# A change to a kernel

A Trainium2 kernel in raw Bass. Each change is traced through the code before it is run; then its result is given, and at the end why.

## The inputs

From the reference program:

~~~python
D_MODEL = 1024
BATCH = 1
SEQ = 256
DEPTH = 2
DEC_BATCH = 8
DEC_SEQ = 1
PAST_LEN = 2048
PAGE_SIZE = 128
D_MIX = 2 * D_MODEL
GROUP_W = D_MIX // 4
SSD_HEAD_DIM = 64
SSD_HEADS = GROUP_W // SSD_HEAD_DIM
SSD_GROUPS = 2
SSD_HPG = SSD_HEADS // SSD_GROUPS
SSD_STATE = 128
CONV_W = 4
SSD_CONV_CH = GROUP_W + 2 * SSD_GROUPS * SSD_STATE
ML_HEADS = 4
ML_HEAD_DIM = GROUP_W // ML_HEADS
MLA_HEADS = 4
MLA_NOPE = 128
MLA_ROPE = 64
MLA_V = GROUP_W // MLA_HEADS
Q_RANK = 3 * D_MODEL // 8
KV_RANK = D_MODEL // 4
ROPE_BASE = 10000.0
X_HEADS = 4
X_HEAD_DIM = GROUP_W // X_HEADS
MEM_LEN = 256
CHUNK = 128
Q_BLOCK = 128
EPS = 1e-6
IN_SIZES = (D_MIX, SSD_CONV_CH, SSD_HEADS, GROUP_W, ML_HEADS, ML_HEADS, GROUP_W, Q_RANK, KV_RANK, MLA_ROPE, GROUP_W)
D_IN = sum(IN_SIZES)
kernel_name = 'hymba_ssd_mlstm_mla_memory_decoder_step'
~~~

The reference program's inputs, by name, type and shape:

~~~text
x_prompt: float32 [1, 256, 1024]
x_sample: float32 [8, 1, 1024]
mem_prompt: float32 [1, 256, 1024]
cache_mla_latent: float32 [2, 160, 128, 256]
cache_mla_krope: float32 [2, 160, 128, 64]
cache_mem_k: float32 [2, 8, 256, 4, 128]
cache_mem_v: float32 [2, 8, 256, 4, 128]
state_ssm: float32 [2, 8, 8, 64, 128]
state_ssm_conv: float32 [2, 8, 3, 1024]
state_mlstm_C: float32 [2, 8, 4, 128, 128]
state_mlstm_n: float32 [2, 8, 4, 128]
state_mlstm_m: float32 [2, 8, 4]
state_mlstm_conv: float32 [2, 8, 3, 512]
page_table: int32 [8, 16]
norm_g: float32 [2, 1024]
w_in: float32 [2, 1024, 5328]
conv_a_w: float32 [2, 4, 1024]
conv_a_b: float32 [2, 1024]
dt_bias: float32 [2, 8]
a_log: float32 [2, 8]
d_skip: float32 [2, 8]
ssd_norm_g: float32 [2, 512]
conv_b_w: float32 [2, 4, 512]
conv_b_b: float32 [2, 512]
w_mq: float32 [2, 4, 128, 128]
w_mk: float32 [2, 4, 128, 128]
w_mv: float32 [2, 4, 128, 128]
b_i: float32 [2, 4]
b_f: float32 [2, 4]
ml_norm_g: float32 [2, 512]
q_norm_g: float32 [2, 384]
kv_norm_g: float32 [2, 256]
w_uq: float32 [2, 384, 4, 192]
w_uk: float32 [2, 256, 4, 128]
w_uv: float32 [2, 256, 4, 128]
qn_nope_g: float32 [2, 128]
qn_rope_g: float32 [2, 64]
kn_nope_g: float32 [2, 128]
kn_rope_g: float32 [2, 64]
mem_norm_g: float32 [2, 1024]
w_mem_k: float32 [2, 1024, 512]
w_mem_v: float32 [2, 1024, 512]
xk_norm_g: float32 [2, 128]
xq_norm_g: float32 [2, 128]
w_out: float32 [2, 2048, 1024]
final_norm_g: float32 [1024]
~~~

## The kernel

This version passes the check below. Parts that the changes do not touch are left out, as marked.

~~~python
import math
from contextlib import ExitStack
import numpy as np
import concourse.bass as bass
from concourse import mybir
from concourse.alu_op_type import AluOpType as ALU
F32 = mybir.dt.float32
ACT = mybir.ActivationFunctionType
LN_EXP = "natural_log_exp_and_others"
AXX = mybir.AxisListType.X
P = 128
DEPTH, D_MODEL, SEQ, NB = 2, 1024, 256, 8
T = SEQ + NB
KT = D_MODEL // P
HEADS = 4
SSD_HEADS, SSD_W = 8, 64
ROPE = 64
Q_TILES, KV_TILES = 3, 2
PAGES, PAGE, POOL = 16, 128, 160
# ... lines 20 to 26 left out
IN_TILES = 43
CT = 12
# ... lines 29 to 31 left out
FIRST_TILES = 23
LATER_TILES = (23, *range(34, 43), *range(24, 34))
TILE_ORDER = (*range(FIRST_TILES), *LATER_TILES)
FILL_BANK = 7
C_NORM, C_CW, C_CB, C_SSD, C_ML, C_Q, C_KV = 0, 8, 56, 68, 72, 76, 79
C_QNN, C_QNR, C_KNN, C_KNR, C_MEM, C_XK, C_XQ, C_D = 81, 82, 83, 84, 85, 93, 94, 95
C_FIN, C_DTB, C_ALOG, C_BI, C_BF, C_M0, C_N0, C_ST = 99, 107, 108, 109, 110, 111, 119, 151
N_PAR = C_ST + CT * 3 * NB
K_ID, K_ONE, K_EPS, K_MASK, K_TRI, K_ROT, K_COS, K_SIN, K_SEL, K_EXP = (
    0, 128, 392, 393, 777, 1161, 1225, 1489, 1753, 2777)
N_CST = 3289
SLOT = 2048
# ... lines 44 to 49 left out
RING_IN = (*range(12), *range(17, 22), 12, 13, 28, 29, 14, 15, 16)
AT_QK, AT_V, AT_OUT = 19, 20, 24
# ... lines 52 to 54 left out
def loads_of(at, a):
    return len([i for i in range(at % 2, at + 1, 2) if not (a and i in NO_SECOND)])
MIX_ORDER = (*range(8), *range(12, 16), *range(8, 12))
MIX_EARLY = 8
N_PRODUCT = {3: 2, 4: 0, 5: 2, 6: 0, 7: 2}
N_SUMS = 4
# ... lines 61 to 69 stand in the diff
    def __call__(self, l, n):
        return self.sem, l * self.per_layer + (n + self.before)
def build(nc, d):
    ctx = ExitStack()
    with ctx:
        def sb(name, shape, dt=F32):
            return ctx.enter_context(nc.sbuf_tensor(name, shape, dt))
        def sig(name, per_layer=1, before=0):
            return Signal(ctx.enter_context(nc.semaphore(name)), per_layer, before)
# ... lines 79 to 82 left out
        xc = sb("xc", [P, CT, T])
        ring = sb("ring", [P, 2, SLOT])
        lat0 = sb("lat0", [P, PAGES, 256])
        lat1 = sb("lat1", [P, PAGES, 256])
        kr = sb("kr", [P, 2, PAGES // 2, PAGE])
        states = sb("states", [P, 2, 2, 512])
        rows = sb("rows", [P, ROWS])
        scr = sb("scr", [P, 2112])
        wsm = sb("wsm", [P, 2, 1024])
        wk = sb("wk", [P, 4, 260])
# ... lines 93 to 99 stand in the diff
        gsmall = sb("gsmall", [SSD_HEADS, 40])
        cols = sb("cols", [P, 2, 32])
        da = sb("da", [P, NB, 4])
        dtx = sb("dtx", [P, NB, 4])
# ... lines 104 to 109 stand in the diff
        ysa = sb("ysa", [P, NB, 4])
        ysb = sb("ysb", [P, NB, 4])
        ysd = sb("ysd", [P, NB, 4])
        pre = sb("pre", [P, 3, 32])
        ssq = sb("ssq", [P, 2, PAGES, 4])
        raws = sb("raws", [P, 2, PAGES, 4])
# ... lines 116 to 121 left out
        ps = ctx.enter_context(nc.psum_tensor("ps", [P, 8, 512], F32))
        gatescr = nc.dram_tensor("gatescr", (16, SEQ), F32, kind="Internal").ap()
        ident = cst[:, K_ID:K_ID + P]
# ... lines 125 to 151 left out
        nrs = scr[:, 4 * T:8 * T].rearrange("p (h t) -> p h t", h=4)
        att = rows[:, :].rearrange("p (u q k) -> p u q k", u=4, q=2)
        attF = scr[:, 1024:2048].rearrange("p (u n) -> p u n", u=2)
        stm = QR[:, :, :].rearrange("p a t -> p (a t)")[:, 0:768].rearrange("p (u i) -> p u i", u=2)
        emm = pt[:, 8:12, 0:SEQ]
        acB = states[:, :, :, :].rearrange("p u s n -> p (u s n)").rearrange("p (h t) -> p h t", h=8)
# ... lines 158 to 166 stand in the diff
        ctxr = G[:, 0:384]
        probz = G[:, 384:960].rearrange("p (j c) -> p j c", j=PAGES)
        probxz = G[:, 960:1032].rearrange("p (a c) -> p a c", a=8)
        psums = G[:, 1032:1096].rearrange("p (b k) -> p b k", b=NB)
        prob8 = G[:, 1096:1352].rearrange("p (u j h) -> p u j h", u=2, j=PAGES)
# ... lines 172 to 174 left out
        first, pages_in, second = sig("first_loads"), sig("pages_in"), sig("second_loads", 64)
# ... lines 176 to 185 left out
        pj_mm, pj_act, pj_dve = sig("proj_mm", IN_TILES), sig("proj_act", 11, 1), sig("proj_dve", 10, 1)
# ... lines 187 to 193 left out
        n_in = sig("norm_in", 5)
# ... lines 195 to 197 left out
        s_mm, s_max, s_exp, s_p, s_t, s_pt, s_y, s_o = (
            sig(f"att_{x}", 8) for x in ("scores", "max", "exp", "prob", "probT", "probT_sb", "y", "out"))
        pre_in, pre_mm, pre_out, pre_row = sig("pre_in"), sig("pre_mm", 3), sig("pre_out"), sig("pre_rows", 2)
        tok_mm, tok_act, tok_dve = sig("tok_mm", 7), sig("tok_act", 4), sig("tok_dve", 3)
        weighted = sig("weighted")
        st_mm, st_out = sig("masked_mm", 6), sig("masked_out", 6)
# ... lines 204 to 206 left out
        fin_mm, fin_out, fin_saved = sig("fin_mm"), sig("fin_out"), sig("fin_saved", 48)
        rows_saved = sig("rows_saved", 16)
# ... lines 209 to 221 stand in the diff
            sig("rows_used", NB), sig("memk_used", NB), sig("decayed", NB), sig("state_new", NB))
        ns_in, nq_mm, uv_mm, a_ready = sig("nstate_in"), sig("nstate_q"), sig("uv_mm"), sig("sample_out")
# ... lines 224 to 232 left out
        def _(sp):
            def one(name, i):
                return d[name][bass.ds(i, 1)].rearrange("o p n -> p (o n)")
            sp.dma_start(par[:, 0:C_CW], one("par", 0)[:, 0:C_CW]).then_inc(norm_in.sem, 16)
            for part in range(2):
                k = slice(part * KT // 2, (part + 1) * KT // 2)
                sp.dma_start(xT[:, k, :], d["xT"][:, k, :]).then_inc(x_in[part].sem, 16)
            sp.dma_start(cst[:, 0:K_MASK], d["cst"][:, 0:K_MASK]).then_inc(first.sem, 16)
            sp.dma_start(pages[:, :], d["pages"]).then_inc(pages_in.sem, 16)
            def places_of(l, b):
                return [sp.value_load(pages[0:1, bass.ds(l * (NB * PAGES) + (b * PAGES + j), 1)],
                                      min_val=0, max_val=DEPTH * POOL - 1) for j in range(PAGES)]
            def load_latents(b, places, first=0, end=PAGES):
                i = b % 3
# ... lines 247 to 263 stand in the diff
            def load_values(l, b):
                sp.dma_start(uT[:, 1024:2048], one("memv", l * NB + b)).then_inc(mv_in.sem, 16)
            def load_states(l, b, u, k):
                sp.wait_ge(*st_saved[u](l, 32 * k))
                sp.dma_start(states[:, u, 0, :], one("ssm", l * NB + b)).then_inc(st_in[u].sem, 16)
                sp.dma_start(states[:, u, 1, :], one("mlC", l * NB + b)).then_inc(st_in[u].sem, 16)
            def load_rows(l, b):
                if type(b) is not int or b:
                    sp.wait_ge(*memk_used(l, b))
                sp.dma_start(memk, one("memk", l * NB + b)).then_inc(mk_in.sem, 16)
                if type(b) is not int or b:
                    sp.wait_ge(*rows_used(l, b))
                sp.dma_start(rows[:, :], d["rowscr"][bass.ds(b, 1), :].rearrange("o n -> (o n)")
                             .partition_broadcast(P)).then_inc(rows_in.sem, 16)
            def load_tables():
                cs = d["cst"]
                sp.dma_start(cst[:, K_MASK:K_ROT], cs[:, K_MASK:K_ROT]).then_inc(second.sem, 16)
                for half in (0, ROPE):
                    sp.dma_start(cst[half:half + ROPE, K_ROT:K_SEL], cs[0:ROPE, K_ROT:K_SEL]).then_inc(second.sem, 16)
                sp.dma_start(cst[0:8, K_SEL:], cs[0:8, K_SEL:]).then_inc(second.sem, 16)
            for l in range(DEPTH):
                sp.wait_ge(*layer_free(l, 0))
                sp.dma_start(par[:, C_CW:], one("par", l)[:, C_CW:]).then_inc(par_in.sem, 16)
                sp.wait_ge(*pj_mm(l, 1))
                sp.dma_start(memn, d["memT"]).then_inc(mem_in.sem, 16)
                sp.wait_ge(*xg_ready(l, KT))
                sp.dma_start(par[:, 0:C_CW], one("par", DEPTH - 1)[:, 0:C_CW]).then_inc(norm_in.sem, 16)
# ... lines 291 to 312 left out
                for at, row, n in ((0, acum, 8), (8, nmx, 4), (12, mT, 4)):
                    sp.dma_start(gatescr[at:at + n], row[0:n, 0:SEQ]).then_inc(gs_saved.sem, 16)
# ... lines 315 to 320 left out
                def load_gate_rows(to, at, n, done):
                    sp.dma_start(to, gatescr[at:at + n].rearrange("h t -> (h t)").partition_broadcast(P)
                                 if to.shape[1] != n else
                                 gatescr[at:at + n].partition_broadcast(P)).then_inc(done.sem, 16)
# ... lines 325 to 329 left out
                sp.dma_start(one("o_mk", l), A1[:, 0:1024]).then_inc(kv_saved.sem, 16)
                sp.wait_ge(*mv_out(l, 1))
                sp.dma_start(one("o_mv", l), A1[:, 1024:2048]).then_inc(kv_saved.sem, 16)
                places = places_of(l, 0)
                sp.wait_ge(*n_in(l, 3))
                load_gate_rows(nmB, 8, 4, nm_in)
                load_latents(0, places, 0, PAGES // 2)
                sp.wait_ge(*r_out(l, 1))
# ... lines 338 to 350 stand in the diff
                sp.wait_ge(*rows_saved(l, 16))
                load_rows(l, 0)
                sp.wait_ge(*fin_out(l, 1))
# ... lines 354 to 380 stand in the diff
                sp.wait_ge(*conv_saved(l, 16))
                sp.sem_inc(layer_free.sem, 1)
# ... lines 383 to 386 left out
        def _(pool):
            def half_chunk(l, at, n, a, free, wide=1024):
                pool.wait_ge(*free)
                weights = d["weights"][CHUNKS * l + n]
                pool.dma_start(ring[:, at % 2, a * 1024:a * 1024 + wide], weights[:, a * 1024:a * 1024 + wide]
                               ).then_inc(slot_in[at % 2][a].sem, 16)
            def in_chunk(l, at):
                n = RING_IN[at]
                for a in range(1 if at in NO_SECOND else 2):
                    if at < 2:
                        free = (o_mm if a else o_half)(l, at - 1)
                    elif at - 2 in (AT_QK, AT_V):
                        free = tok_mm(l, 3 if at - 2 == AT_QK else 7)
                    else:
                        tile = min(2 * RING_IN[at - 2] + a, IN_TILES - 1)
                        free = pj_mm(l, TILE_ORDER.index(tile) + 1)
                    half_chunk(l, at, n, a, free, 512 if at == AT_V else 1024)
            def out_chunk(l, m):
                at = AT_OUT + m
                for a in range(2):
# ... lines 407 to 413 stand in the diff
                    in_chunk(l, at)
# ... lines 415 to 422 left out
                def load_rotary(b, first=0, end=PAGES):
                    u = b % 2
                    places = [pool.value_load(pages[0:1, bass.ds(l * (NB * PAGES) + (b * PAGES + j), 1)],
                                              min_val=0, max_val=DEPTH * POOL - 1) for j in range(first, end)]
                    pool.wait_ge(*rot_mm(l, max(0, b - 1)))
                    for j, page in zip(range(first, end), places):
                        half = ROPE * (j // 8)
                        pool.dma_start(kr[half:half + ROPE, u, j % 8, :],
                                       d["krope"][bass.ds(page, 1)].rearrange("o p n -> p (o n)")).then_inc(kr_in[u].sem, 16)
                pool.wait_ge(pages_in.sem, 16)
                for at in range(12, AT_OUT):
                    in_chunk(l, at)
                    if 15 <= at < 19:
                        half = PAGES // 2 * ((at - 15) % 2)
# ... lines 437 to 451 left out
        def _(pe):
# ... lines 453 to 459 left out
            def later(l, m):
                i = LATER_TILES.index(m)
                at = RING_IN.index(m // 2)
# ... lines 463 to 521 left out
            def masked(l, item):
# ... lines 523 to 526 left out
                mm(ps[:, 6, 256:384], k[:, P:256], q[:, P:256], start=True, stop=True).then_inc(st_mm.sem, 1)
            def recur(l, n):
# ... lines 529 to 539 left out
                for out, v in sets:
# ... lines 541 to 567 stand in the diff
            def context(l, b, u, final=False):
                pe.wait_ge(*p_exp(l, b + 1))
                pe.wait_ge(*mv_in(l, 16 * b + 16))
                for j in range(PAGES):
                    q = 32 * (j % 4)
                    mm(ps[q:q + 32, 7, 128:384], probz[:, j, 4:36], latb[b % 3][:, j, :], start=False, stop=False)
# ... lines 574 to 578 left out
            def by_feature(l):
                pe.wait_ge(*cx_out(l, 1))
                for c in range(3):
# ... lines 582 to 600 stand in the diff
            for l in range(DEPTH):
# ... lines 602 to 728 left out
                for h in range(8):
# ... lines 730 to 748 left out
                    last.then_inc(s_y.sem, 1)
                pe.wait_ge(*pre_in(l, 1))
                for h in range(HEADS):
                    for c in range(2):
                        at = (c * 4 + h) * NB
# ... lines 754 to 756 left out
                mm(ps[:, 6, 64:96], ones, pre[:, 2, :], start=False, stop=True).then_inc(pre_mm.sem, 1)
                pe.wait_ge(*fill_out(l, LATER_TILES.index(27) + 1))
                for h in range(HEADS):
                    last = mm(ps[0:NB, FILL_BANK, h * P:(h + 1) * P], pt[:, XQ + h, SEQ:T], ident, start=True, stop=True)
                last.then_inc(pre_mm.sem, 1)
# ... lines 762 to 764 left out
                pe.wait_ge(*xc_ready(l, 1))
# ... lines 766 to 771 stand in the diff
                last.then_inc(tok_mm.sem, 1)
                for m in range(2):
                    for h in range(HEADS):
                        last = mm(ps[:, 4 + m, h * P:(h + 1) * P], xc[:, 8 + h, m * P:(m + 1) * P], wq[:, 1, h, :],
# ... lines 776 to 784 left out
                for m in range(2):
                    for h in range(4):
# ... lines 787 to 792 stand in the diff
                        last = nc.tensor.transpose(ps[:, 4, m * 256 + h * P:m * 256 + (h + 1) * P],
                                                   xc[:, 4 + h, m * P:(m + 1) * P], ident)
# ... lines 795 to 802 left out
                last.then_inc(pre_mm.sem, 1)
# ... lines 804 to 829 left out
                pe.wait_ge(*ns_in(l, 1))
# ... lines 831 to 838 stand in the diff
                pe.wait_ge(*mx_d(l, 1))
# ... lines 840 to 879 left out
        def _(act):
# ... lines 881 to 885 left out
            def squares(l, k, parts):
                if k:
                    act.wait_ge(*n_ss(l, max(k - 1, 1)))
                for i, (rows_, first_tile, src, n) in enumerate(parts):
                    tiles, width = src.shape[1], src.shape[2]
# ... lines 891 to 898 left out
            def probs(l, h):
                act.wait_ge(*s_max(l, h + 1))
                for q in range(2):
                    a = att[:, h % 4, q, 0:SEQ if h < 4 else (q + 1) * P]
# ... lines 903 to 917 stand in the diff
            def exps(l, b, u, q):
                if not q:
                    act.wait_ge(*s_sub(l, b + 1))
                    act.wait_ge(*cx_mm(l, b))
                by_page = prob8[:, u].rearrange("p (w i) h -> p i w h", i=4)
                to = probz[32 * q:32 * q + 32, :, 4 * b:4 * b + 8].rearrange("p (w g) h -> p g w h", g=4)
                for g in range(4):
                    fn(to[:, g], by_page[32 * g:32 * g + 32, q], ACT.Exp, scale=MLA_SCALE)
                if q == 3:
                    fn(probxz[:, :, b:b + 2], probx2[:, u].rearrange("p m h c -> p (m h) c"), ACT.Exp, scale=X_SCALE)
                    fn(owns[:, b, :], sm[:, u, 24:28], ACT.Exp, scale=MLA_SCALE).then_inc(p_exp.sem, 1)
            def save_states(l, b, u):
                act.wait_ge(*st_new(l, b + 1))
                for s, name in ((0, "o_ssm_s"), (1, "o_C_s")):
                    act.dma_start(d[name][bass.ds(l * NB + b, 1)].rearrange("o p n -> p (o n)"), states[:, u, s, :]
                                  ).then_inc(st_saved[u].sem, 16)
            def sample(l, b):
                u = b % 2
# ... lines 936 to 948 stand in the diff
                fn(u3[:, k, :], xT[:, k, :], ACT.Square).then_inc(x_first.sem, 1)
            act.wait_ge(first.sem, 16)
# ... lines 951 to 953 left out
            for l in range(DEPTH):
                x_root(l)
                act.wait_ge(*layer_free(l, 0))
                def tile_out(m):
                    act.wait_ge(*pj_mm(l, m + 1))
                    fn(pt[:, m, :], ps[:, (m + 2) % 4, 0:T], ACT.Copy).then_inc(pj_act.sem, 1)
                def later_out(m):
                    act.wait_ge(*pj_mm(l, TILE_ORDER.index(m) + 1))
                    fn(pt[:, m, :], ps[:, FILL_BANK, 0:T], ACT.Copy).then_inc(fill_out.sem, 1)
# ... lines 963 to 965 left out
                fn(memsq, memn, ACT.Square).then_inc(m_sq.sem, 1)
# ... lines 967 to 1018 left out
                def product_roots(k):
                    half = 2 * (k % 2)
# ... lines 1021 to 1037 left out
                for h in range(8):
# ... lines 1039 to 1042 left out
                    fn(attF[:, h % 2, 0:n], ps[:, 2 + h % 2, 0:n], ACT.Copy).then_inc(s_pt.sem, 1)
# ... lines 1044 to 1050 left out
                fn(mlq, ps[:, 0:4, 0:T], ACT.Copy).then_inc(tok_act.sem, 1)
                act.wait_ge(*tok_mm(l, 2))
                fn(mlk, ps[:, 0:4, 0:T], ACT.Copy, scale=K_SCALE).then_inc(tok_act.sem, 1)
                act.wait_ge(*tok_mm(l, 3))
                fn(ktok, ps[:, 4:6, :], ACT.Copy, scale=K_SCALE).then_inc(tok_act.sem, 1)
                act.wait_ge(*tok_mm(l, 6))
                fn(btok[:, :, :], ps[:, 4, :].rearrange("p (m n) -> p m n", m=2), ACT.Copy).then_inc(tok_act.sem, 1)
# ... lines 1058 to 1068 left out
                fn(pt[:, OG:OG + 4, :], pt[:, OG:OG + 4, :], ACT.Sigmoid).then_inc(z_ready.sem, 1)
                nc.scalar.preload_act_table_set(LN_EXP)
# ... lines 1071 to 1076 stand in the diff
                act.wait_ge(*a_ready(l, 1))
                fn(nsq_ssd, xc[:, 0:4, :], ACT.Square, scale=(2 * P) ** -0.5).then_inc(n_sq.sem, 1)
                fn(nsq[1], xc[:, 8:12, :], ACT.Square, scale=P ** -0.5).then_inc(n_sq.sem, 1)
                for q in range(4):
                    exps(l, NB - 1, 1, q)
# ... lines 1082 to 1091 left out
        def _(dve):
            tt, ts, stt = nc.vector.tensor_tensor, nc.vector.tensor_scalar, nc.vector.scalar_tensor_tensor
            red, copy = nc.vector.tensor_reduce, nc.vector.tensor_copy
# ... lines 1095 to 1113 left out
            def rec_out(l, n):
# ... lines 1115 to 1121 left out
                else:
# ... lines 1123 to 1126 left out
                    copy(xc[:, 8 + h, 0:SEQ], ps[:, 2 + h % 2, 0:SEQ])
                    dve.drain()
                    tt(e, ps[:, 4 + h % 2, 0:SEQ], e, ALU.max).then_inc(ry_out.sem, 1)
            def divide(h):
# ... lines 1131 to 1140 stand in the diff
                    dve.drain()
                if s == 0:
# ... lines 1143 to 1169 left out
            def softmax_max(l, b, u):
# ... lines 1171 to 1176 left out
                red(sm[:, u, 4:8], sx[:, u].rearrange("p m h -> p h m"), AXX, ALU.max).then_inc(mx_in.sem, 1)
            def last_max(l):
# ... lines 1179 to 1181 left out
                ts(sm[0:8, 0, 48:56], ident[0:8, 0:8], sm[0:8, 0, 40:41], None, ALU.mult).then_inc(mx_d.sem, 1)
# ... lines 1183 to 1185 left out
            def softmax_shift(l, b, u):
# ... lines 1187 to 1192 left out
                tt(prob[:, u], prob[:, u], over(sm[:, u, 8:12], PAGES, 1), ALU.subtract)
                tt(probx[:, u], sx[:, u], over(sm[:, u, 12:16], 2, 1), ALU.subtract)
                tt(sm[:, u, 24:28], at_b(scur, b), sm[:, u, 8:12], ALU.subtract).then_inc(s_sub.sem, 1)
            def softmax_sum(l, b):
                dve.wait_ge(*p_exp(l, b + 1))
# ... lines 1198 to 1206 stand in the diff
                dve.wait_ge(*z_ready(l, 2))
                tt(xc[:, 8:12, SEQ:T], by(ysb[:, :, :]), pre[:, 1, :].rearrange("p (h b) -> p h b", h=4), ALU.mult)
                tt(xc[:, 0:4, SEQ:T], xc[:, 0:4, SEQ:T], over(par[:, C_D:C_D + 4], NB), ALU.mult)
                dve.drain()
                tt(xc[:, 8:12, :], xc[:, 8:12, :], pt[:, OG:OG + 4, :], ALU.mult)
# ... lines 1212 to 1251 stand in the diff
                    if j == 9:
                        dve.wait_ge(*decayed(l, b + 1))
                        update(l, b, u, 0)
                    if j == 11:
                        update(l, b, u, 1).then_inc(rows_used.sem, 1)
                    if j == 12 and b == NB - 1:
# ... lines 1258 to 1264 stand in the diff
                dve.sem_inc(st_saved[u].sem, 32)
            nc.vector.memset(qrs[:, :, :], 0.0)
# ... lines 1267 to 1274 left out
            tt(u3[:, 0:2], u3[:, 0:2], u3[:, 2:4], ALU.add).then_inc(x_sq.sem, KT)
            dve.wait_ge(first.sem, 16)
# ... lines 1277 to 1279 left out
            for l in range(DEPTH):
# ... lines 1281 to 1286 left out
                dve.wait_ge(*pj_mm(l, 2))
# ... lines 1288 to 1404 left out
                for k in range(3, 8):
                    bank, half, head = N_PRODUCT[k], 2 * (k % 2), 2 * (k in (4, 7))
                    dst, g = (QR, C_QNR) if k == 5 else (qn, C_QNN) if k < 5 else (kn, C_KNN)
# ... lines 1408 to 1423 left out
                def att_max(h):
# ... lines 1425 to 1428 left out
                    for q in range(2):
                        src, dst = ps[:, S_BANK[h % 3], q * 256:(q + 1) * 256], att[:, h % 4, q, :]
# ... lines 1431 to 1478 left out
                for half in range(2):
                    to = qrs[ROPE * half:ROPE * (half + 1), :, 0:4].rearrange("p b (s e) -> p e s b", e=2)
                    for e in range(2):
                        copy(to[:, e], QR[ROPE * e:ROPE * (e + 1), 0:2, SEQ:T])
                dve.wait_ge(*pre_mm(l, 1))
# ... lines 1484 to 1496 stand in the diff
                dve.wait_ge(*tok_mm(l, 5))
# ... lines 1498 to 1511 left out
                dve.wait_ge(*pre_mm(l, 3))
                copy(rows[0:NB, 0:1536].rearrange("p (k n) -> p k n", k=3), ps[0:NB, 0:3, :]).then_inc(pre_row.sem, 1)
                def mask(item):
                    dve.wait_ge(*st_mm(l, item + 1))
# ... lines 1516 to 1619 left out
def constants():
# ... lines 1621 to 1630 left out
    half = ROPE // 2
# ... lines 1632 to 1637 left out
    c[0:ROPE, K_COS:K_COS + T] = np.tile(np.cos(ang), (2, 1))
    c[0:ROPE, K_SIN:K_SIN + T] = np.tile(np.sin(ang), (2, 1))
# ... lines 1640 to 1644 left out
def lay_in(x):
    x = {k: np.asarray(v) for k, v in x.items()}
    L = DEPTH
    def tiles(a):
        return np.swapaxes(a.reshape(*a.shape[:-1], -1, P), -1, -2)
    def rows_(a, n=P):
# ... lines 1651 to 1696 left out
    first = 0
    for part, chunks in ((w_in, IN_CHUNKS), (mk, 2), (mv, 2), (uq, 2), (ml, 2), (out, OUT_TILES)):
        part = part.reshape(L, chunks, P, -1)
# ... lines 1700 to 1709 left out
def lay_out(r):
    L = DEPTH
# ... lines 1712 to 1747 left out
~~~

## The check

Each version is built for the chip and then run in the instruction-level simulator with its race detector on. The run must end, and the outputs must be finite and agree with the reference within bounds. A version can fail by a data race, a semaphore race, a deadlock, NaN or inf, wrong values, a read of memory that it has not written, or a refusal by the build. The simulator fills memory that was never written with NaN and refuses most reads of bytes that still belong to an earlier tile.

## Change 1, to the kernel above

~~~diff
--- before.py
+++ after.py
@@ -61,9 +61,21 @@
 ROPE_SUMS_NEXT = 37
 S_BANK = (0, 1, 6)
 LOADS = tuple(len(range(i, NB, 3)) for i in range(3))
-TURN_AHEAD = {4: 0, 5: 1}
-TURN_START = {1: (1, 0), 2: (1, 1), 10: (2, 0), 11: (2, 1), 14: (3, 0), 15: (3, 1)}
-TURN_STEPS = {5: (2, 0), 6: (2, 1), 13: (3, 0), 14: (3, 1)}
+TILES = 2 * PAGES
+KEY_BANKS, SKEW = 7, 2
+STEPS = 8 * 2 * PAGES // 4
+ROTARY_AT, ROTARY_ENTRY = 15, 8
+ENTRIES = TILES + 1
+ZERO_AT, CONTEXT_AT = 24, 44
+WIDE = 520
+TURN_AHEAD = {9: 0, 10: 1}
+TURN_START = {1: (0, 2), 3: (0, 3), 9: (1, 0), 12: (1, 1), 15: (1, 2)}
+TURN_STEPS = {2: (0, 3), 6: (1, 0), 10: (1, 1), 14: (1, 2)}
+DIVIDE_AT = (2, 5, 12, 13)
+def key_bank(b, i):
+    return (ENTRIES * b + (i if i < ROTARY_ENTRY else i + 1)) % KEY_BANKS
+def rotary_bank(b):
+    return (ENTRIES * b + ROTARY_ENTRY) % KEY_BANKS
 class Signal:
     def __init__(self, sem, per_layer, before=0):
         self.sem, self.per_layer, self.before = sem, per_layer, before
@@ -93,7 +105,8 @@
         par = sb("par", [P, N_PAR])
         gates_all = sb("gates", [P, 9, T])
         gates = gates_all[0:SSD_HEADS]
-        softp = sb("softp", [SSD_HEADS, 2, T])
+        softp_all = sb("softp", [P, 2, T])
+        softp = softp_all[0:SSD_HEADS]
         QR = sb("QR", [P, 3, T])
         btok = sb("btok", [P, 2, 256])
         dtmp = sb("dtmp", [P, 512])
@@ -104,6 +117,7 @@
         gb = sb("gb", [P, 3, NB, 4])
         wv = sb("wv", [P, NB, 4])
         qabs = sb("qabs", [P, NB, 2, 4])
+        qwide = sb("qwide", [P, 4, NB, 2, 4])
         qrs = sb("qrs", [P, NB, 32])
         scur = sb("scur", [P, NB, 4])
         ctxall = sb("ctxall", [P, 2, 4, NB])
@@ -158,9 +172,13 @@
         nmB = pt[:, GATE:GATE + 4, :].rearrange("p a t -> p (a t)")[:, 0:4 * SEQ].rearrange("p (h t) -> p h t", h=4)
         lat2 = pt[:, 0:16, :].rearrange("p a t -> p (a t)")[:, 0:4096].rearrange("p (j n) -> p j n", j=PAGES)
         latb = [lat0, lat1, lat2]
-        blocks = scr[:, 0:SLOT].rearrange("p (j g b) -> p j g b", j=8, g=8)
-        latT = [ring[:, s, :].rearrange("p (c i w n) -> p c w i n", c=2, i=4, w=2) for s in range(2)]
-        rot = xc[:, 4:8, :].rearrange("p a t -> p (a t)")[:, 0:512].rearrange("p (j n) -> p j n", j=PAGES)
+        latT = [ring[:, p // 2, 1024 * (p % 2):1024 * (p % 2) + 1024].rearrange("p (j g b) -> p j g b", j=8, g=4)
+                for p in range(4)]
+        xBC = xc[:, 4:8, :].rearrange("p a t -> p (a t)")
+        wkf = wk[:, :, :].rearrange("p a n -> p (a n)")
+        wkw = [scr[:, WIDE * w:WIDE * w + WIDE] for w in range(4)]
+        wkw += [t[:, WIDE * w:WIDE * w + WIDE] for t in (xBC, wkf) for w in range(2)]
+        rot = softp_all[:, :, :].rearrange("p a t -> p (a t)")[:, 0:512].rearrange("p (j n) -> p j n", j=PAGES)
         sqd = [btok[:, :, :].rearrange("p a n -> p (a n)"), QR[:, :, :].rearrange("p a t -> p (a t)")[:, 0:512]]
         asm = sm[:, 0, 0:32].rearrange("p (u i) -> p u i", u=4)
         G = gates_all[:, :, :].rearrange("p a t -> p (a t)")
@@ -209,13 +227,14 @@
         lat_low = [sig(f"lat{i}_low_in", 16 * 8 * LOADS[i]) for i in range(3)]
         kr_in = [sig("rotary0_in", 16 * 16 * 4), sig("rotary1_in", 16 * 16 * 4)]
         lat_high = [sig(f"lat{i}_high_in", 16 * 8 * LOADS[i]) for i in range(3)]
-        turned, latT_in = sig("blocks_turned", 4 * NB), [sig(f"latT{i}_in", 16 * 16 * NB) for i in range(2)]
+        turned, wide_in = sig("blocks_turned", 4 * NB), sig("wide_weights_in", 16 * 12)
+        qw_mm, qw_out = sig("wide_query_mm"), sig("wide_query_out")
         mk_in, mv_in, rows_in = sig("memk_in", 16 * NB), sig("memv_in", 16 * NB), sig("rows_in", 16 * NB)
         st_in = [sig("state0_in", 32 * 4), sig("state1_in", 32 * 4)]
         st_saved = [sig("state0_saved", 32 * 4, 32), sig("state1_saved", 32 * 4, 32)]
         q_in, cr_mm, cr_out = sig("query_in", NB), sig("context_by_feature"), sig("context_ready")
         rot_mm, rot_out = sig("rotary_scores", NB), sig("rotary_turned", NB)
-        k_mm, k_sq, k_red = sig("key_mm", PAGES * NB), sig("key_squares", PAGES * NB, 2), sig("key_sums", PAGES * NB, 2)
+        k_mm, k_sq, k_red = sig("key_mm", TILES * NB), sig("key_squares", TILES * NB), sig("key_sums", PAGES * NB)
         k_rs, mx_in, mx_all, s_sub = sig("key_rstd", NB), sig("max_in", NB, 2), sig("max_all", NB - 1), sig("shifted", NB)
         p_exp, p_sum, cx_mm, cx_out = sig("probs", NB), sig("prob_sums"), sig("context", NB, 2), sig("context_out")
         rows_used, memk_used, decayed, st_new = (
@@ -247,17 +266,11 @@
                 for j in range(first, end):
                     done = lat_low[i] if j < PAGES // 2 else lat_high[i]
                     sp.dma_start(latb[i][:, j, :], one("lat", places[j])).then_inc(done.sem, 16)
-            def spread(l, n):
-                sp.wait_ge(*turned(l, 2 * n + 2))
-                if n < 2:
-                    sp.wait_ge(*pj_mm(l, TILE_ORDER.index(31 + 2 * n) + 1))
-                else:
-                    sp.wait_ge(*k_mm(l, 8 * (n - 1)))
-                for i in range(4):
-                    rows_i = blocks[32 * i:32 * i + 32].rearrange("p (c q) g b -> p q c (g b)", c=2)
-                    for q in range(4):
-                        to = ring[32 * q:32 * q + 32, n % 2, :].rearrange("p (c i n) -> p i c n", c=2, i=4)
-                        sp.dma_start(to[:, i], rows_i[:, q]).then_inc(latT_in[n % 2].sem, 16)
+            def load_wide(l, to, c, first, n):
+                src = one("wsm", l)[:, 0:1024].rearrange("(w a) (c n) -> a c w n", a=32, c=2)[:, c, first:first + n]
+                for q in range(4):
+                    dst = to[32 * q:32 * q + 32, 0:n * WIDE].rearrange("p (w n) -> p w n", w=n)
+                    sp.dma_start(dst[:, :, 4:516], src).then_inc(wide_in.sem, 16)
             def load_big(l, n, c, wide=SLOT):
                 weights = d["weights"][bass.ds(CHUNKS * l + (n + c), 1)].rearrange("o p n -> p (o n)")
                 sp.dma_start(big[c][:, 0:wide], weights[:, 0:wide]).then_inc(big_in[c].sem, 16)
@@ -338,13 +351,20 @@
                 sp.dma_start(one("o_kr", l), QR[0:ROPE, 2, :]).then_inc(saved.sem, 16)
                 sp.wait_ge(*g_scan(l, 1))
                 sp.dma_start(one("o_m", l), mT[0:4, :]).then_inc(saved.sem, 16)
+                sp.wait_ge(*n_in(l, 5))
+                load_wide(l, wkf, 1, 2, 2)
+                sp.wait_ge(*s_y(l, 8))
+                load_wide(l, scr, 0, 0, 4)
                 sp.wait_ge(*conv_saved(l, 16))
                 sp.wait_ge(*tok_mm(l, 7))
                 load_gate_rows(emm, 12, 4, mt_in)
                 sp.wait_ge(*pre_row(l, 2))
                 sp.dma_start(d["rowscr"], rows[0:NB, :]).then_inc(rows_saved.sem, 16)
                 high = places_of(l, 0)
-                spread(l, 0)
+                sp.wait_ge(*pre_mm(l, 3))
+                sp.wait_ge(*st_mm(l, 2))
+                load_wide(l, xBC, 1, 0, 2)
+                places = places_of(l, 1)
                 sp.wait_ge(*ry_mm(l, 12))
                 load_latents(0, high, PAGES // 2, PAGES)
                 load_states(l, 0, 0, 0)
@@ -354,27 +374,22 @@
                 sp.dma_start(one("o_ssm", l), A1[:, 0:512]).then_inc(fin_saved.sem, 16)
                 sp.dma_start(one("o_C", l), A1[:, 512:1024]).then_inc(fin_saved.sem, 16)
                 sp.dma_start(one("o_n", l), A1[0:1, 1024:1536]).then_inc(fin_saved.sem, 16)
-                places = places_of(l, 1)
-                spread(l, 1)
                 sp.wait_ge(*fin_saved(l, 48))
                 load_latents(1, places)
                 for b in range(NB):
                     if b + 2 < NB:
                         places = places_of(l, b + 2)
-                    if b:
-                        spread(l, 2 * b + 1)
                     if b + 1 < NB:
                         load_states(l, b + 1, (b + 1) % 2, (b + 1) // 2)
-                        spread(l, 2 * b + 2)
                     if b:
                         sp.wait_ge(*cx_mm(l, b))
                     else:
-                        sp.wait_ge(*k_red(l, 9))
+                        sp.wait_ge(*k_red(l, DIVIDE_AT[-1] + 2))
                     load_values(l, b)
+                    if b + 1 < NB:
+                        load_rows(l, b + 1)
                     if b + 2 < NB:
                         load_latents(b + 2, places)
-                    if b + 1 < NB:
-                        load_rows(l, b + 1)
                 sp.wait_ge(*ns_in(l, 1))
                 sp.dma_start(one("o_ns", l), par[:, C_N0:C_N0 + 32]).then_inc(saved.sem, 16)
                 sp.wait_ge(*saved(l, 80))
@@ -407,7 +422,7 @@
                     if m >= 2:
                         free = (o_mm if a else o_half)(l, m - 1)
                     else:
-                        free = k_mm(l, PAGES * NB - 8 * (1 - m))
+                        free = k_mm(l, TILES * NB - 16 * (1 - m))
                     half_chunk(l, at, R_OUT + m, a, free)
             for l in range(DEPTH):
                 for at in range(12):
@@ -541,27 +556,41 @@
                     mm(out, v[0], dec[:, n % 4, 0:256], start=True, stop=False)
                     last = mm(out[:, P:256], v[1], dec[:, n % 4, 256:384], start=False, stop=True)
                 last.then_inc(ry_mm.sem, 1)
-            def keys(l, b, u, g):
-                if g % 4 == 0:
-                    pe.wait_ge(*latT_in[g // 4](l, 16 * 16 * (b + 1)))
-                for q in range(2):
-                    j = 2 * g + q
-                    pe.wait_ge(*k_sq(l, PAGES * b + (j - 1)))
-                    at = 2 * u
-                    for half in range(2):
-                        for c in range(2):
-                            last = mm(ps[:, 1 + 2 * (j % 2) + half, 0:258], latT[j // 8][:, c, j % 8 // 4, j % 4, :],
-                                      wk[:, 2 * c + half, at:at + 258], start=c == 0, stop=c == 1)
-                    last.then_inc(k_mm.sem, 1)
-            def rotary(l, b, u):
-                pe.wait_ge(*kr_in[u](l, 16 * 16 * (b // 2 + 1)))
-                pe.wait_ge(*rot_out(l, b))
-                for half in range(2):
-                    r = slice(ROPE * half, ROPE * (half + 1))
-                    for c in range(4):
-                        last = mm(ps[32 * c:32 * c + 32, 5 + half, 0:256], qrs[r, b, :], kr[r, u, c::4, :],
-                                  start=True, stop=True)
-                last.then_inc(rot_mm.sem, 1)
+            def bank_free(l, b, entry):
+                before, e = divmod(ENTRIES * b + entry - KEY_BANKS, ENTRIES)
+                if before < 0:
+                    return
+                if e == ROTARY_ENTRY:
+                    pe.wait_ge(*rot_out(l, before + 1))
+                else:
+                    pe.wait_ge(*k_sq(l, TILES * before + (e if e < ROTARY_ENTRY else e - 1) + 1))
+            def keys(l, step):
+                for q in range(4):
+                    group, w = divmod(step - SKEW * q, 8)
+                    if not 0 <= group < NB * 8:
+                        continue
+                    b, p, half = group // 8, group % 8 // 2, group % 2
+                    n, u, rows_ = 4 * group + q, b % 2, slice(32 * q, 32 * q + 32)
+                    if w == 0:
+                        bank_free(l, b, n % TILES + (n % TILES >= ROTARY_ENTRY))
+                        if not half and q == 0:
+                            pe.wait_ge(*turned(l, 4 * b + p + 1))
+                    first = 260 if half else 4 * u
+                    width = 260 if half == u else 256
+                    last = mm(ps[:, key_bank(b, n % TILES), 0:width], latT[p][rows_, w].rearrange("p g b -> p (g b)"),
+                              wkw[w][rows_, first:first + width], start=w == 0, stop=w == 7)
+                    if w == 7:
+                        last.then_inc(k_mm.sem, 1)
+            def rotary(l, b, u, half):
+                if not half:
+                    pe.wait_ge(*kr_in[u](l, 16 * 16 * (b // 2 + 1)))
+                    bank_free(l, b, ROTARY_ENTRY)
+                r = slice(ROPE * half, ROPE * (half + 1))
+                for c in range(4):
+                    last = mm(ps[32 * c:32 * c + 32, rotary_bank(b), 256 * half:256 * half + 256], qrs[r, b, :],
+                              kr[r, u, c::4, :], start=True, stop=True)
+                if half:
+                    last.then_inc(rot_mm.sem, 1)
             def no_context(l):
                 pe.wait_ge(*nq_out(l, 1))
                 mm(ps[:, 7, 128:512], cst[:, K_MASK:K_MASK + P], cst[:, 0:384], start=True, stop=False)
@@ -582,19 +611,22 @@
                     last = mm(ps[:, 7, 32 * c + 32:32 * c + 64], ctxr[:, c * P:(c + 1) * P],
                               pick[:, 32 * (c // 2):32 * (c // 2) + 32], start=True, stop=True)
                 last.then_inc(cr_mm.sem, 1)
-            def sample(l, b):
-                u = b % 2
-                if b:
-                    pe.wait_ge(*mx_in(l, b - 1))
-                pe.wait_ge(*q_in(l, b + 1))
-                for g in range(8):
-                    if g == 1:
-                        rotary(l, b, u)
-                    if g == 3 and not b:
+            def samples(l):
+                pe.wait_ge(*wide_in(l, 16 * 12))
+                for step in range(STEPS * NB + 3 * SKEW):
+                    b, at = divmod(step, STEPS)
+                    u = b % 2
+                    if at == 0 and b < NB:
+                        pe.wait_ge(*q_in(l, b + 1))
+                        if b:
+                            pe.wait_ge(*mx_in(l, b - 1))
+                    if at in (ROTARY_AT, ROTARY_AT + 1):
+                        rotary(l, b, u, at - ROTARY_AT)
+                    if at == ZERO_AT and not b:
                         no_context(l)
-                    if g == 5 and b:
+                    if at == CONTEXT_AT and b:
                         context(l, b - 1, 1 - u)
-                    keys(l, b, u, g)
+                    keys(l, step)
             pe.sem_inc(o_mm.sem, 2)
             pe.sem_inc(o_half.sem, 2)
             pe.sem_inc(cx_mm.sem, 2)
@@ -766,6 +798,11 @@
                 for h in range(HEADS):
                     last = mm(ps[:, h, 0:T], wq[:, 0, h, :], xc[:, 8 + h, :], start=True, stop=True)
                 last.then_inc(tok_mm.sem, 1)
+                for w in range(4):
+                    for q in range(4):
+                        last = mm(ps[32 * q:32 * q + 32, 6, 128 + 64 * w:192 + 64 * w], ident[:, 32 * w:32 * w + 32],
+                                  qabs[:, :, :, :].rearrange("p b c h -> p (b c h)"), start=True, stop=True)
+                last.then_inc(qw_mm.sem, 1)
                 pe.wait_ge(*tok_act(l, 1))
                 for h in range(HEADS):
                     last = mm(ps[:, h, 0:T], wq[:, 1, h, :], xc[:, 8 + h, :], start=True, stop=True)
@@ -787,6 +824,7 @@
                         last = nc.tensor.transpose(ps[:, 2 + m, h * P:(h + 1) * P], xc[:, h, m * P:(m + 1) * P], ident)
                 last.then_inc(tok_mm.sem, 1)
                 pe.wait_ge(*pre_row(l, 1))
+                pe.wait_ge(*qw_out(l, 1))
                 pe.wait_ge(*tok_act(l, 3))
                 for m in range(2):
                     for h in range(2):
@@ -831,8 +869,7 @@
                 pe.wait_ge(*fill_out(l, len(LATER_TILES)))
                 mm(ps[:, 7, 0:32], ones, pre[:, 0, :], start=True, stop=True).then_inc(nq_mm.sem, 1)
                 pe.wait_ge(*fin_out(l, 1))
-                for b in range(NB):
-                    sample(l, b)
+                samples(l)
                 pe.wait_ge(*mx_in(l, NB))
                 mm(ps[0:8, 6, P:2 * P], sm[:, 1, 0:8], ident, start=True, stop=True).then_inc(mx_t.sem, 1)
                 sums(l, 8, 0, [[(P, nsq_ssd[:, 2 * i + j, :]) for j in range(2)] for i in range(2)])
@@ -903,15 +940,22 @@
                     last = fn(a, a, ACT.Exp, bias=asm[:, h % 4, q:q + 1],
                               accum_out=asm[:, h % 4, 2 + q:3 + q])
                 last.then_inc(s_exp.sem, 1)
-            def square(l, b, j, u):
-                n = PAGES * b + j
+            def square(l, b, i, u):
+                n, half = TILES * b + i, i // 4 % 2
                 act.wait_ge(*k_mm(l, n + 1))
-                first_bank, scores_at, keys_at = 1 + 2 * (j % 2), 256 * u, 2 - 2 * u
-                fn(raws[:, u, j, :].rearrange("p (a h) -> p a h", a=2),
-                   ps[:, first_bank:first_bank + 2, scores_at:scores_at + 2], ACT.Copy)
-                act.wait_ge(*k_red(l, n - 1))
-                fn(sqd[j % 2].rearrange("p (a n) -> p a n", a=2),
-                   ps[:, first_bank:first_bank + 2, keys_at:keys_at + 256], ACT.Square).then_inc(k_sq.sem, 1)
+                if half == u:
+                    fn(raws[:, u, i // 8 * 4 + i % 4, :], ps[:, key_bank(b, i), 256 * u:256 * u + 4], ACT.Copy)
+                if i % 2 == 0 and n >= 4:
+                    act.wait_ge(*k_red(l, n // 2 - 1))
+                first_key = 0 if u or half else 4
+                fn(sqd[n // 2 % 2][:, 256 * (n % 2):256 * (n % 2) + 256], ps[:, key_bank(b, i), first_key:first_key + 256],
+                   ACT.Square).then_inc(k_sq.sem, 1)
+            def query(l, b):
+                u = b % 2
+                for to, c, first, n in ((scr, 0, 0, 4), (xBC, 1, 0, 2), (wkf, 1, 2, 2)):
+                    dst = to[:, 0:n * WIDE].rearrange("p (w n) -> p w n", w=n)[:, :, 516 * u:516 * u + 4]
+                    last = fn(dst, qwide[:, first:first + n, b, c, :], ACT.Copy)
+                last.then_inc(q_in.sem, 1)
             def key_roots(l, b, u):
                 act.wait_ge(*k_red(l, PAGES * b + PAGES))
                 root(ssq[:, u], ssq[:, u], 1.0 / P).then_inc(k_rs.sem, 1)
@@ -936,13 +980,14 @@
                 if b:
                     save_states(l, b - 1, 1 - u)
                     key_roots(l, b - 1, 1 - u)
-                for j in range(PAGES):
-                    square(l, b, j, u)
-                    if 5 <= j < 9 and b:
-                        exps(l, b - 1, 1 - u, j - 5)
+                for i in range(TILES):
+                    square(l, b, i, u)
+                    if i == 8 and b and b + 1 < NB:
+                        query(l, b + 1)
+                    if i in (11, 13, 15, 17) and b:
+                        exps(l, b - 1, 1 - u, (i - 11) // 2)
             nc.scalar.preload_act_table_set(LN_EXP)
             act.sem_inc(pj_act.sem, 1)
-            act.sem_inc(k_sq.sem, 2)
             for part in range(2):
                 k = slice(part * KT // 2, (part + 1) * KT // 2)
                 act.wait_ge(x_in[part].sem, 16)
@@ -1071,6 +1116,9 @@
                 act.wait_ge(*fin_mm(l, 1))
                 fn(A1[:, 0:1024], ps[:, 0:2, :], ACT.Copy)
                 fn(A1[0:1, 1024:1536], ps[0:1, 2, :], ACT.Copy).then_inc(fin_out.sem, 1)
+                act.wait_ge(*qw_out(l, 1))
+                query(l, 0)
+                query(l, 1)
                 for b in range(NB):
                     sample(l, b)
                 key_roots(l, NB - 1, 1)
@@ -1131,10 +1179,11 @@
                 nc.vector.reciprocal(emm[:, h, :], emm[:, h, :])
                 dve.drain()
                 tt(xc[:, 8 + h, 0:SEQ], xc[:, 8 + h, 0:SEQ], emm[:, h, :], ALU.mult)
-            def key_sum(l, b, u, j):
-                dve.wait_ge(*k_sq(l, PAGES * b + (j + 1)))
-                red(ssq[:, u, j, :], sqd[j % 2].rearrange("p (h n) -> p h n", h=4), AXX, ALU.add
-                    ).then_inc(k_red.sem, 1)
+            def key_sum(l, b, u, g):
+                first, half = g // 4 * 4 + 2 * (g % 2), g // 2 % 2
+                dve.wait_ge(*k_sq(l, TILES * b + 2 * g + 2))
+                red(ssq[:, u, first:first + 2, 2 * half:2 * half + 2],
+                    sqd[g % 2].rearrange("p (t h n) -> p t h n", t=2, h=2), AXX, ALU.add).then_inc(k_red.sem, 1)
             def update(l, b, u, s):
                 st = states[:, u, s, :].rearrange("p (h n) -> p h n", h=4)
                 if s:
@@ -1198,9 +1247,6 @@
                 to = psums[:, bass.ds(b, 1), :].rearrange("p o k -> p (o k)")
                 red(to[:, 0:4], probz[:, :, bass.ds(4 * b + 4, 4)].rearrange("p j h -> p h j"), AXX, ALU.add)
                 return red(to[:, 4:8], probxz[:, :, bass.ds(b + 1, 1)].rearrange("p (m h) o -> p h (m o)", m=2), AXX, ALU.add)
-            def query(l, b, u):
-                copy(wk[:, :, 258 * u:258 * u + 2], qabs[:, bass.ds(b, 1), :, :].rearrange("p o c (a h) -> p (o c a) h", a=2)
-                     ).then_inc(q_in.sem, 1)
             def gated(l):
                 by = lambda ap: ap.rearrange("p b h -> p h b")
                 dve.drain()
@@ -1212,40 +1258,38 @@
                 tt(xc[:, 0:4, SEQ:T], xc[:, 0:4, SEQ:T], by(ysa[:, :, :]), ALU.add)
                 dve.drain()
                 tt(xc[:, 0:4, :], xc[:, 0:4, :], pt[:, Z:Z + 4, :], ALU.mult).then_inc(a_ready.sem, 1)
-            def turn(l, n, part):
-                b, half = n // 2, n % 2
-                if not part:
-                    dve.wait_ge(*(lat_high if half else lat_low)[b % 3](l, 16 * 8 * (b // 3 + 1)))
-                    if n:
-                        dve.wait_ge(*latT_in[(n - 1) % 2](l, 16 * 16 * ((n - 1) // 2 + 1)))
-                first = 8 * half + 4 * part
-                nc.vector.transpose(blocks[:, :, 4 * part:4 * part + 4, :].rearrange("p j g b -> p g j b"),
-                                    latb[b % 3][:, first:first + 4, :].rearrange("p g (j a) -> p g j a", j=8)
+            def turn(l, b, p):
+                if p % 2 == 0:
+                    dve.wait_ge(*(lat_high if p else lat_low)[b % 3](l, 16 * 8 * (b // 3 + 1)))
+                if b:
+                    dve.wait_ge(*k_mm(l, TILES * (b - 1) + 8 * p + 8))
+                elif p % 2 == 0:
+                    dve.wait_ge(*pj_mm(l, TILE_ORDER.index(33 if p else 31) + 1))
+                nc.vector.transpose(latT[p].rearrange("p j g b -> p g j b"),
+                                    latb[b % 3][:, 4 * p:4 * p + 4, :].rearrange("p g (j a) -> p g j a", j=8)
                                     ).then_inc(turned.sem, 1)
             def rotary_turn(l, b):
                 dve.wait_ge(*rot_mm(l, b + 1))
-                nc.vector.transpose(rot, ps[:, 5:7, 0:256]).then_inc(rot_out.sem, 1)
+                nc.vector.transpose(rot, ps[:, rotary_bank(b), :]).then_inc(rot_out.sem, 1)
             def sample(l, b):
                 u = b % 2
                 if b:
                     softmax_max(l, b - 1, 1 - u)
                 for j in range(PAGES):
                     key_sum(l, b, u, j)
-                    if j == 3:
+                    if j == 4:
                         rotary_turn(l, b)
                     if b:
-                        if j == 2 and b + 1 < NB:
-                            query(l, b + 1, 1 - u)
                         if j == 4:
                             softmax_shift(l, b - 1, 1 - u)
                         if j == 10:
                             softmax_sum(l, b - 1)
                     else:
-                        if j in (1, 3, 5, 7):
-                            divide((1, 3, 5, 7).index(j))
+                        if j in DIVIDE_AT:
+                            divide(DIVIDE_AT.index(j))
                     steps = TURN_STEPS if b else TURN_START
-                    if j in steps and b + 1 < NB:
-                        turn(l, 2 * b + steps[j][0], steps[j][1])
+                    if j in steps and b + steps[j][0] < NB:
+                        turn(l, b + steps[j][0], steps[j][1])
                     if j == 8:
                         dve.wait_ge(*rows_in(l, 16 * b + 16))
                         mem_scores(l, b, u)
@@ -1258,7 +1302,6 @@
                         gated(l)
             dve.sem_inc(layer_free.sem, 4)
             dve.sem_inc(pj_dve.sem, 1)
-            dve.sem_inc(k_red.sem, 2)
             dve.sem_inc(mx_in.sem, 2)
             dve.sem_inc(o_out.sem, 2)
             for u in range(2):
@@ -1484,13 +1527,12 @@
                 copy(qabs[:, :, :, :].rearrange("p b c h -> p (c h) b"), ps[:, 6, 0:64].rearrange("p (n b) -> p n b", b=NB))
                 copy(scur[:, :, :].rearrange("p b h -> p h b"), ps[:, 6, 64:96].rearrange("p (h b) -> p h b", h=4)
                      ).then_inc(pre_out.sem, 1)
-                dve.drain()
-                query(l, 0, 0)
-                query(l, 1, 1)
                 dve.wait_ge(*pre_mm(l, 2))
                 copy(rows[0:NB, ROW_X:ROW_X + 512], ps[0:NB, FILL_BANK, :]).then_inc(pre_row.sem, 1)
                 dve.wait_ge(*xc_ready(l, 1))
                 tt(dtx[:, :, :], dtx[:, :, :], xc[:, 0:4, SEQ:T].rearrange("p q b -> p b q"), ALU.mult)
+                dve.wait_ge(*qw_mm(l, 1))
+                copy(qwide[:, :, :, :, :].rearrange("p w b c h -> p (w b c h)"), ps[:, 6, 128:384]).then_inc(qw_out.sem, 1)
                 dve.wait_ge(*kv_saved(l, 32))
                 dve.wait_ge(*tok_mm(l, 4))
                 copy(vtok, ps[:, 0:2, :]).then_inc(tok_dve.sem, 1)
~~~

### Trace

1. Hunks in order.
- Constants: 7 key banks, `SKEW`, `STEPS` = 64, `ENTRIES` = 33, new turn tables, `DIVIDE_AT`, two bank functions.
- `softp` widened to 128 partitions; `qwide` added (256 floats, 1 KiB).
- Aliases: `latT` becomes four 1024-column ring pieces; `wkw` is eight 520-wide weight blocks over `scr`, `xBC`, `wkf`; `rot` moves into `softp_all`.
- Signals: `latT_in` goes; `wide_in`, `qw_mm`, `qw_out` arrive; `k_mm` and `k_sq` count 256 a layer; the seeds of `k_sq` and `k_red` go.
- SP: `spread` becomes `load_wide`; `load_rows` moves ahead of `load_latents`.
- Pool: `out_chunk` wait rescaled.
- PE: `keys`, `rotary`, `samples` rewritten; 16 matmuls make `qw_mm`.
- ACT: `square` per tile, `query` moved here. DVE: `key_sum`, `turn`, `rotary_turn`, the `qwide` copy.

2. Wide weights. `src` for c is [32, n, 512]; `dst[:, :, 4:516]` is [32, n, 512]. Four quadrants times three calls is 12 DMAs, 192 increments, and PE waits `wide_in(l, 16 * 12)`; layer 1 waits 384. Widths: `scr` 4·520 = 2080 ≤ 2112; `xBC` 1040 ≤ 1056; `wkf` 1040 = 4·260. All fit.

3. Does the query land where keys read it? `query` writes columns `516 * u` to +4. Half 0, u=0 reads 0:260 (query, keys 0-255); half 1, u=0 reads 260:516; half 0, u=1 reads 4:260; half 1, u=1 reads 260:520 (keys, query). `raws` reads column `256 * u`, and `first_key` is 4 only for half 0, u=0. These agree. `qwide` block w is partitions 32w of `qabs` copied to four quadrants; blocks 0-3 serve c=0, and xBC/wkf hold w 0,1 and 2,3 of c=1.

4. Is the layout of scores still right? `turn` transposes 32×32 blocks: partition 32q+a of `latT[p]`, block j, page g, token b. Matmul (p, q) sums over eight blocks and gives output partition 32g+b for page 4p+g, token 32q+b. `exps` sends `by_page[32 * g:..., q]` to quadrant q, page 4w+g. The index `i // 8 * 4 + i % 4` is 4p+q, so it matches.

5. Key sums. g=0 reads i=0,1: first 0, half 0. g=3 reads i=6,7: first 2, half 1. g=15 reads i=30,31: first 14, half 1, waiting `32b+32`. Buffer `n // 2 % 2` equals g % 2. ACT before pair k waits `k_red` = k−1, so pair k−2 is summed. The unwaited pairs 0 and 1 of a layer follow the ACT wait on `fin_mm`. The removed seeds match the removed `before`.

6. Banks. Live entries at step 16 are 9 and group 1's 5, 6, 7: banks 2, 5, 6, 0. Rotary entry 8 is bank 1. Entry 15 (i=14, step 28) needs `rot_out(b+1)`; DVE gives it at j=4 after `k_sq` 10, whose i=9 ends at step 25. Entry 0 of sample 1 is 33−7 = 26, i=25, `k_sq(26)`. Bank 7 is never a key bank, so the context sum there survives. Row tiles of different q hold distinct banks throughout.

7. Two rotary halves use different row tiles and one bank. The Trainium skill's page on PSUM says different row tiles may not write one bank at the same time. Half 0 (rows 0-63) issues at step 15 and half 1 (rows 64-127) at step 16, with four key matmuls between. The q=0 and q=1 ones reuse rows 0-63 after half 0; q=2 and q=3 stand ahead of half 1 on its rows, and the TensorE page has matmuls start and end in program order. Columns differ and neither half accumulates. The spacing closes the ordinary overlap; exact drain cover is not stated.

8. Turn waits. b=0, p=0 waits tile 31, p=2 tile 33; p=1 and p=3 follow on DVE. For slots 0 and 1 the last chunks are n=15 (tiles 30, 31) and n=16 (32, 33). Later, `turn(b+1, 0)` at j=6 waits `k_mm` 32b+8; p=1 at j=10 waits 32b+16; p=2 at j=14 waits 32b+24; p=3 next sample j=2 waits 32b+32. Increments of `turned` stay in p order and total 32. PE asks p=3 at step 48. No cycle among these. `TURN_AHEAD` moves to 9 and 10, and now waits tile 31 in the recurrence; where PE issues that tile is left out.

9. Cycle search across engines. Context of b−1 at step 44 needs `p_exp(b)`; ACT makes it at i=17, whose matmul ends at step 32+7+2 = 41. ACT blocks at i=11 on `s_sub`, which DVE gives at j=4. `query(b+1)` at i=8 follows `k_mm(32b+9)`, so every read by b−1 of that slot is over, and PE needs it only at step 64(b+1).

10. SP loop. Iteration 0 waits `k_red` 15, `key_sum(14)`, which follows the divide at j=13, so `emm` is free before lat2 is loaded. Iteration b waits context b−1, then rows after j=11 of sample b, then latents b+2 into the buffer of b−1. Turn needs those at sample b+1, j=6. Last trip b=7 loads values only. `out_chunk` m=0 waits 240 (p 0, 1 done), m=1 waits 256.

11. `qw_mm` reads `qabs` and writes bank 6 columns 128:384, while DVE reads bank 6 columns 0:96 until `pre_out`. Does PE wait `pre_out` first? Printed just before is `xc_ready`; lines 762 to 764 are left out. The read-out is closed the other way: DVE waits `qw_mm`, PE waits `qw_out` before reusing the bank. The missing wait cannot be asserted.

12. Early overwrites. `xBC` waits `pre_mm` 3, `st_mm` 2 and `conv_saved`; the transposes of `xc[:, 4 + h]` precede `pre_mm` 3. `scr` waits `s_y` 8, closing `attF`; `wkf` waits `n_in` 5. Other readers of `scr` and `wk` are in lines left out. `softp` rows are gate scratch; `rot` is written only in the samples.

13. Correction to step 9: `query(0)` and `query(1)` also need `qwide`; `act.wait_ge(*qw_out(l, 1))` stands before them, so nothing unwritten is read. SP now holds `high` and `places` together, at most 32 registers; the Trainium skill gives no limit.

14. Weighing. No printed line yields a certain fault. The riskiest new access is the `qw_mm` read of `qabs` and its write in bank 6, resting on a PE wait in lines left out; next the shared rotary bank, closed by `ROTARY_AT + 1` and program order. Among key operands the riskiest is `wkw`, closed by `wide_in(l, 16 * 12)` with `q_in`. The forecast is a pass, with a data race as the likeliest alternative.

Verdict before the run: it passes the check (chance of passing: 68 in 100).

### Result

The version failed with a data race.

~~~text
PsumBankConflict: PSUM bank conflict (core 0): PE WRITE(ps) and the earlier PE WRITE(ps) both use PSUM bank 1, partitions 0-31, and nothing orders them: the earlier instruction is PE instruction #756 and engine PE is only synchronized with PE instructions through #733. PSUM collision: two Tensor Engine matmuls from different row tiles (stationary operands at SBUF partitions 0 and 64, tiling mode 64x32) write the same PSUM bank quadrant (partitions 0-31 and 0-31) without ordering. The PE array runs different row tiles of one tiling mode concurrently; on trn2 this is NRT error 1004 (PSUM_COLLISION) at 4 or more fp32 columns per matmul and silently wrong sums at 1-2 columns.
Prior Instruction I-9235 :  PE Matmult wait:S[key_squares]>=2 out=[dt.float32@ps_set+512:[[4096, 32], [1, 256]]] in=[dt.float32@kr_set:[[2048, 64], [512, 2], [1, 128]], dt.float32@qrs_set:[[256, 64], [1, 32]]] start_tensor_calc=True stop_tensor_calc=True tile_size=(64, 32) tile_position=(0, 0) 
Current Instruction I-9243 :  PE Matmult out=[dt.float32@ps_set+768:[[4096, 32], [1, 256]]] in=[dt.float32@kr_set+131072:[[2048, 64], [512, 2], [1, 128]], dt.float32@qrs_set+16384:[[256, 64], [1, 32]]] start_tensor_calc=True stop_tensor_calc=True tile_size=(64, 32) tile_position=(64, 0) 
~~~

## Trying a fix

Step 7 names this pair but closes it by spacing. The message's prior write is `rotary` half 0, rows 0-63, `ps_set+512`: bank 1, column 0. Its current write is half 1, rows 64-127, `ps_set+768`: the same bank, column 256. The rewritten `rotary` sends both to `rotary_bank(b)`, which is 8 % 7 = 1 for sample 0. Four key matmuls between them are no completion wait, and PE is synchronized only through #733, before #756. One repair is to make half 1 wait for half 0's completion. A signal on half 0's last matmul does this and keeps the seven-bank rotation; a second rotary bank would alter every entry. Within a layer's `samples`, key banks pass between row tiles only after `bank_free` waits, so the slip has no printed twin there.

~~~diff
--- before.py
+++ after.py
@@ -235,4 +235,5 @@
         q_in, cr_mm, cr_out = sig("query_in", NB), sig("context_by_feature"), sig("context_ready")
         rot_mm, rot_out = sig("rotary_scores", NB), sig("rotary_turned", NB)
+        rot_half = sig("rotary_half", NB)
         k_mm, k_sq, k_red = sig("key_mm", TILES * NB), sig("key_squares", TILES * NB), sig("key_sums", PAGES * NB)
         k_rs, mx_in, mx_all, s_sub = sig("key_rstd", NB), sig("max_in", NB, 2), sig("max_all", NB - 1), sig("shifted", NB)
@@ -586,10 +587,11 @@
                     pe.wait_ge(*kr_in[u](l, 16 * 16 * (b // 2 + 1)))
                     bank_free(l, b, ROTARY_ENTRY)
+                else:
+                    pe.wait_ge(*rot_half(l, b + 1))
                 r = slice(ROPE * half, ROPE * (half + 1))
                 for c in range(4):
                     last = mm(ps[32 * c:32 * c + 32, rotary_bank(b), 256 * half:256 * half + 256], qrs[r, b, :],
                               kr[r, u, c::4, :], start=True, stop=True)
-                if half:
-                    last.then_inc(rot_mm.sem, 1)
+                last.then_inc((rot_mm if half else rot_half).sem, 1)
             def no_context(l):
                 pe.wait_ge(*nq_out(l, 1))
~~~

Half 0 raises `rotary_half` once a sample and half 1 waits for 8l + b + 1, so the two row tiles are ordered in every sample. The increment precedes its wait on PE, so no cycle arises, and the next increment follows that wait. The patch costs one semaphore; the total stands partly in lines left out. Most of the sample loop had not run when the check stopped, so a hidden second fault is the main risk. Chance of passing: 75 in 100.

The patched version passed the check.

The run confirms that ordering half 1 behind half 0 was all the check still wanted; it is no chip run. The added wait cures the fault and keeps the seven-bank rotation; the two halves may no longer overlap. "a second rotary bank would alter every entry" overstates: with one more entry a sample, sample 0 keeps its banks for i below 8. The cost of that alternative would be new bank arithmetic from there on.

## Why change 1 failed

The deciding rule is on the Trainium skill's PSUM page: different row tiles may not write one bank at the same time, and software must order them; disjoint columns do not help. Before the change `5 + half` kept the halves in two banks. Whether a chip would be harmed is unclear: an overlap raises 1004 or corrupts data, but the key matmuls on rows 64-127 may delay half 1 enough; the simulator's message does not settle that timing.

The trace in hindsight. Step 7 went wrong. It named the exact pair and the rule, then closed them with "The spacing closes the ordinary overlap; exact drain cover is not stated." It took four intervening matmuls and program order for an ordering. The TensorE page reports in-order starts and ends, but also row tiles running concurrently about 4 ns apart. Step 7 itself admitted that drain cover was unstated.

The printed code showed the gap: `if not half:` guards both waits of `rotary`, and at step 15 w is 7, 5, 3 and 1, so no key matmul calls `bank_free` and nothing on PE waits for half 0 to complete.

Step 14 repeated the error, calling the bank closed by `ROTARY_AT + 1`, and ranked it below the `qabs` question of step 11. Its opening, "No printed line yields a certain fault", was false as well, because the printed `rotary` holds the whole unordered pair. That question was no established fault; the patched version leaves those lines unchanged and passes. The recounted numbers of steps 5, 6, 8 and 9 hold.

To carry over. When a change moves matmuls from different row tiles of one tiling mode into one PSUM bank and quadrant, look for a completion wait or an explicit drain between them; program order, disjoint columns or other matmuls in between are neither.
